# A change to a kernel

A Trainium2 kernel in Tile for eight cores. Each change is traced through the code before it is run; then its result is given, and at the end why.

## The inputs

From the reference program:

~~~python
D_MODEL = 1024
BATCH = 1
SEQ = 512
DEPTH = 1
POOL_WIDTH = D_MODEL // 2
POOL_GROUPS = 4
POOL_GROUP_WIDTH = POOL_WIDTH // POOL_GROUPS
POOL_WINDOWS = (2, 4, 8, 16)
CONV_WIDTH = D_MODEL // 2
CONV_KERNEL = 31
N_BRANCHES = 2
IN_WIDTH = POOL_WIDTH + 2 * CONV_WIDTH + N_BRANCHES * D_MODEL
PEER_HEADS = 8
PEER_KEY_DIM = 256
PEER_HALF_DIM = PEER_KEY_DIM // 2
N_KEYS = 128
N_EXPERTS = N_KEYS * N_KEYS
PEER_TOPK_HALF = 16
PEER_TOPK = 16
PEER_CHUNK = 128
N_MOD = 6
EPS = 1e-6
kernel_name = "hybrid_pool_conformer_peer_adaln"
_drawn_inputs = setup_float32
def setup_float32(seed: int = 0) -> dict:
    key = jax.random.key(0)
    ks = jax.random.split(key, 24)
    def nrm(k, shape, scale):
        return jax.random.normal(k, shape, jnp.float32) * scale
    def gain(k, shape):
        return 1.0 + 0.05 * jax.random.normal(k, shape, jnp.float32)
    L = DEPTH
    return {
        "x": nrm(ks[0], (BATCH, SEQ, D_MODEL), 1.0),
        "c": nrm(ks[1], (BATCH, D_MODEL), 1.0),
        "ada_w": nrm(ks[2], (L, D_MODEL, N_MOD * D_MODEL), 0.5 * D_MODEL ** -0.5),
        "ada_b": nrm(ks[3], (L, N_MOD * D_MODEL), 0.01),
        "norm1_g": gain(ks[4], (L, D_MODEL)),
        "w_in": nrm(ks[5], (L, D_MODEL, IN_WIDTH), D_MODEL ** -0.5),
        "b_in": nrm(ks[6], (L, IN_WIDTH), 0.01),
        "pool_w": nrm(ks[7], (L, POOL_GROUPS, POOL_GROUP_WIDTH, POOL_GROUP_WIDTH), POOL_GROUP_WIDTH ** -0.5),
        "pool_scale": gain(ks[8], (L, POOL_WIDTH)),
        "pool_up": nrm(ks[9], (L, POOL_WIDTH, D_MODEL), POOL_WIDTH ** -0.5),
        "dw_kernel": nrm(ks[10], (L, CONV_KERNEL, CONV_WIDTH), CONV_KERNEL ** -0.5),
        "dw_bias": nrm(ks[11], (L, CONV_WIDTH), 0.01),
        "conv_ln_g": gain(ks[12], (L, CONV_WIDTH)),
        "conv_ln_b": nrm(ks[13], (L, CONV_WIDTH), 0.01),
        "conv_out": nrm(ks[14], (L, CONV_WIDTH, D_MODEL), CONV_WIDTH ** -0.5),
        "w_out": nrm(ks[15], (L, D_MODEL, D_MODEL), D_MODEL ** -0.5),
        "norm2_g": gain(ks[16], (L, D_MODEL)),
        "w_query": nrm(ks[17], (L, D_MODEL, PEER_HEADS * PEER_KEY_DIM), D_MODEL ** -0.5),
        "sub_keys_1": nrm(ks[18], (L, N_KEYS, PEER_HALF_DIM), PEER_HALF_DIM ** -0.5),
        "sub_keys_2": nrm(ks[19], (L, N_KEYS, PEER_HALF_DIM), PEER_HALF_DIM ** -0.5),
        "expert_u": nrm(ks[20], (L, N_EXPERTS, D_MODEL), D_MODEL ** -0.5),
        "expert_v": nrm(ks[21], (L, N_EXPERTS, D_MODEL), PEER_HEADS ** -0.5),
        "final_g": gain(ks[22], (D_MODEL,)),
    }
def setup_float32(seed=0):
    import zlib
    import numpy as np
    out = dict(_drawn_inputs(seed))
    spreads = {}
    factors = {'ada_b': 5.793,
     'norm1_g': 4.995,
     'b_in': 32.221,
     'pool_scale': 6.507,
     'dw_bias': 53.14,
     'conv_ln_g': 48.409,
     'conv_ln_b': 64.0,
     'norm2_g': 22.096}
    for name, (base, spread) in spreads.items():
        noise = np.random.default_rng([zlib.crc32(name.encode()), seed]).standard_normal(out[name].shape)
        drawn = base * np.exp(spread * noise) if base else spread * noise
        out[name] = __import__('jax').numpy.asarray(drawn.astype(out[name].dtype))
    for name, factor in factors.items():
        out[name] = (out[name] * factor).astype(out[name].dtype)
    return out
def setup_inputs():
    return {k: jnp.asarray(v).astype(jnp.bfloat16) for k, v in setup_float32(0).items()}
~~~

## The kernel

This version passes the check below. Parts that the changes do not touch are left out, as marked.

~~~python
from contextlib import ExitStack
import concourse.bass as bass
from concourse import mybir
F32 = mybir.dt.float32
BF = mybir.dt.bfloat16
I32 = mybir.dt.int32
U16 = mybir.dt.uint16
ALU = mybir.AluOpType
ACTF = mybir.ActivationFunctionType
AX = mybir.AxisListType
G8 = [list(range(8))]
P = 128
NOSYNC = mybir.DependencyInfo(mybir.DependencyClass.NoSync, mybir.DependencyReason.SCHED_ONLY)
SYNC = mybir.DependencyInfo(mybir.DependencyClass.Sync, mybir.DependencyReason.DATA)
class InOrder:
    def __init__(self, tc, eng):
        self._tc, self._eng, self._last = tc, eng, None
    def __getattr__(self, name):
        f = getattr(self._eng, name)
        def call(*a, **k):
            r = f(*a, **k)
            if self._last is not None:
                self._tc.add_manual_dep(r.ins, self._last, NOSYNC, reason="program order")
            self._last = r.ins.name
            return r
        return call
def input_shard_spec():
    m = ("core_a", "core_b", "hbm")
    return {"expert_u": (None, m, None), "expert_v": (None, m, None)}
def bc(ap, shape, axis):
    return ap.unsqueeze(axis).to_broadcast(shape)
def exchange(tc, *jobs):
    with tc.collective(replica_groups=G8, shared_outs=[j[0] for j in jobs], sems=len(jobs)) as cc:
        incs = [cc.remote_dma_broadcast_einops(o, i, remote_sem=sem, **kw) for sem, (o, i, kw) in zip(cc.sems, jobs)]
        for sem, inc, (o, i, kw) in zip(cc.sems, incs, jobs):
            cc.wait_inc(sem, inc, acquire=[o])
def kernel(tc, ins, outs):
    nc = tc.nc
    V, S, PE, GP = InOrder(tc, nc.vector), InOrder(tc, nc.scalar), InOrder(tc, nc.tensor), nc.gpsimd
    SP = InOrder(tc, nc.sync)
    D = {k: ins[k] for k in ins}
# ... lines 42 to 45 left out
    def load(out, in_, depth=3, after=None):
        d = SP.dma_start(out=out, in_=in_)
        if depth and len(window) >= depth:
            tc.add_manual_dep(d.ins, window[-depth].ins.name, SYNC, reason="load window")
        if after is not None:
            tc.add_manual_dep(d.ins, after.ins.name, SYNC, reason="load order")
        window.append(d)
        return d
    es = ExitStack()
    with es:
# ... lines 56 to 63 left out
        x_t = pX.tile([P, 4, 1024], BF, name="x_t")
        x3 = D["x"][0].rearrange("(a p u) d -> p a (u d)", p=P, u=2)
        SP.dma_start(out=x_t[:, 0:2, :].rearrange("p u d -> p (u d)"), in_=x3[:, 0, :])
        st1 = sm.tile([P, P], BF, name="st1")
# ... lines 68 to 70 left out
        st2 = sm.tile([P, P], BF, name="st2")
        nc.scalar.dma_start(out=st2[0:56, :].rearrange("r (c p) -> r c p", c=2), in_=bc(D["b_in"][0].rearrange("(r p) -> r p", p=64), [56, 2, 64], 1))
        ada1 = pX.tile([P, 8, 256], BF, name="ada1")
# ... lines 74 to 77 left out
        st3 = sm.tile([P, P], BF, name="st3")
        wz = sm.tile([P, 512], BF, name="wz")
        V.memset(wz[:], 0.0)
        iota_f = const.tile([P, P], F32, name="iota_f")
        GP.iota(iota_f[:], [[1, P]], base=0, channel_multiplier=0, allow_small_or_imprecise_dtypes=True)
        eps = const.tile([P, 1], F32, name="eps")
        GP.memset(eps[:], 1e-6)
        pidx = const.tile([P, 1], F32, name="pidx")
        GP.iota(pidx[:], [[0, 1]], base=0, channel_multiplier=1, allow_small_or_imprecise_dtypes=True)
        nhalf = const.tile([P, 4], F32, name="nhalf")
        GP.memset(nhalf[:], -0.5)
        pi_i = const.tile([P, 1], I32, name="pi_i")
        GP.iota(pi_i[:], [[0, 1]], base=0, channel_multiplier=1)
        id_b = const.tile([P, P], BF, name="id_b")
        V.tensor_scalar(id_b[:], iota_f[:], pidx[:], None, ALU.is_equal)
        warm = sm.tile([P, 1], F32, name="warm")
        S.activation(warm[:], pidx[:], ACTF.Tanh)
        id2 = sm.tile([P, 64], BF, name="id2")
        V.tensor_tensor(id2[:], id_b[:, 0:64], id_b[:, 64:128], ALU.add)
        tapsP = sm.tile([P, 8, 20], F32, name="tapsP")
        GP.memset(tapsP[:], 0.0)
        corr = sm.tile([P, 8, 8], F32, name="corr")
        t1row = sm.tile([P, 8], F32, name="t1row")
# ... lines 101 to 107 left out
        TAPc = sm.tile([P, 2, 16], F32, name="TAPc")
        GP.memset(TAPc[:], 0.0)
        TAPp = sm.tile([P, 2, 9], F32, name="TAPp")
        X = big.tile([P, 15 + 256], BF, name="X")
        GP.memset(X[:, 0:15], 0.0)
        Xp = big.tile([P, 8 + 256], BF, name="Xp")
        GP.memset(Xp[:, 0:8], 0.0)
        xT = big.tile([P, 8, 2, 256], BF, name="xT")
        rd = sm.tile([P, 4, P], BF, name="rd")
        BI = sm.tile([P, 5], F32, name="BI")
        ones512 = const.tile([P, 64], BF, name="ones512")
        GP.memset(ones512[:], 1.0 / 512)
        ones1024 = const.tile([P, P], BF, name="ones1024")
        GP.memset(ones1024[:], 1.0 / 1024)
        ones_b = const.tile([P, P], BF, name="ones_b")
        GP.memset(ones_b[:], 1.0)
        ones_f = const.tile([P, P], F32, name="ones_f")
# ... lines 125 to 128 left out
        rc = sm.tile([P, 8], F32, name="rc")
# ... lines 130 to 133 left out
        ps = ps_es.enter_context(tc.psum_pool(name="ps1", bufs=1))
        def tile_tp():
            return ps.tile([P, 8, P], BF, name="tp", tag="tp", bufs=2)
        wm = ps.tile([P, 512], F32, name="wm")
        def keep_warm(n):
            for _ in range(n):
                PE.matmul(wm[:], lhsT=wz[:, 0:P], rhs=wz[:], start=True, stop=True)
# ... lines 141 to 143 left out
        th = sm.tile([P, 8], F32, name="cth")
        S.activation(th[:], tpc[:, 0, 0:8], ACTF.Tanh, scale=0.5)
        ca = sm.tile([P, 8], F32, name="ca")
        V.scalar_tensor_tensor(ca[:], th[:], 1.0, tpc[:, 0, 0:8], ALU.add, ALU.mult)
        diagp = big.tile([P, 9, 2, 64], BF, name="diagp")
        for o in range(2):
            GP.tensor_tensor(diagp[:, :, o, :], bc(id2[:], [P, 9, 64], 1), bc(TAPp[:, o], [P, 9, 64], 2), ALU.mult)
        ca2 = sm.tile([P, 8, 2], BF, name="ca2")
        V.tensor_scalar(ca2[:, :, 0], ca[:], 0.5, None, ALU.mult)
        V.scalar_tensor_tensor(ca2[:, :, 1], ca[:], 0.5, ca2[:, :, 0], ALU.mult, ALU.subtract)
        def modcols(ada, nj, dst, tag):
            t = ps.tile([P, 4, 2], F32, name=tag, tag="misc", bufs=2)
            for j in range(nj):
                for k in range(8):
                    PE.matmul(t[:, j, :], lhsT=ada[:, k, j * P:(j + 1) * P], rhs=ca2[:, k, :], start=(k == 0), stop=(k == 7))
            return V.tensor_reduce(dst, t[:, 0:nj, :], op=ALU.add, axis=AX.X)
        C = const.tile([P, 64], F32, name="C")
        NG1, AB = C[:, 8:16], C[:, 16:64]
        ss = sm.tile([P, 5], F32, name="ss")
        sqj = [pX.tile([P, 1024], BF, name=f"sqj{i}") for i in range(2)]
        def x_square(a):
            S.activation(sqj[0][:], x_t[:, a, :], ACTF.Square, scale=1.0 / 32, accum_out=ss[:, a:a + 1])
        xtp = []
        def x_tr(a):
            t = ps.tile([P, 8, P], BF, name="tpx", tag="mm", bufs=3)
            xtp.append(t)
            for k in range(8):
                PE.transpose(t[:, k, :], x_t[:, a, k * P:(k + 1) * P], id_b[:])
        def x_evac(a, e):
            (S.copy if e is S else V.tensor_copy)(xT[:, :, a % 2, P * (a // 2):P * (a // 2) + P], xtp[a][:])
# ... lines 174 to 178 left out
        m1own = sm.tile([P, 2], F32, name="m1own")
# ... lines 180 to 184 left out
        M1 = sm.tile([P, 8, 2], F32, name="M1")
        exchange(tc, (M1[:], m1own[:], dict(repeat="R p j -> S p R j")))
        win = pA.tile([P, 8, 512], BF, name="win")
        w3 = D["w_in"][0].rearrange("(k p) n -> p k n", p=P)
        for n, (lo, hi, off, wd) in enumerate(((192, 256, 1024, 64), (64, 128, 512, 64), (0, 64, 0, 64), (256, 512, 1536, 256))):
# ... lines 190 to 196 left out
        poolw = big.tile([P, 8, P], BF, name="poolw")
        load(poolw[0:64], D["pool_w"][0].rearrange("g (h c) d -> c (g h) d", c=64))
        pup = big.tile([P, 4, 1024], BF, name="pup")
        for i in range(2):
            load(pup[:, 2 * i:2 * i + 2, :], D["pool_up"][0].rearrange("(g p) n -> p g n", p=P)[:, 2 * i:2 * i + 2, :])
        cvw = big.tile([P, 4, 1024], BF, name="cvw")
        def load_cv(i, **kw):
            load(cvw[:, 2 * i:2 * i + 2, :], D["conv_out"][0].rearrange("(r p) n -> p r n", p=P)[:, 2 * i:2 * i + 2, :], **kw)
        load_cv(0)
        load_cv(1)
        ada2 = pA.tile([P, 8, 512], BF, name="ada2")
        a2v = D["ada_w"][0][:, bass.ds(sp * 512 + 2048, 512)].rearrange("(k p) n -> p k n", p=P)
        wout = big.tile([P, 8, 1024], BF, name="wout")
        wq = const.tile([P, 8, 256], BF, name="wq")
        keys = const.tile([P, 2, P], BF, name="keys")
        U3 = D["expert_u"][0].rearrange("(a p) d -> p a d", p=P)
        GP = InOrder(tc, nc.gpsimd)
        keep_warm(3)
        x_tr(2)
        tps2 = ps.tile([P, P], BF, name="tps2", tag="misc", bufs=2)
        PE.transpose(tps2[:, 0:88], st2[0:88, :], id_b[0:88, 0:88])
        C2 = sm.tile([P, 88], F32, name="C2")
        DWB, DWK = C2[:, 56:57], C2[:, 57:88]
        x_tr(3)
        a1 = sm.tile([P, 8], F32, name="a1")
        ws = pA.tile([P, 8, 512], BF, name="ws")
        M1f = M1[:].rearrange("p r j -> p (r j)")
        def scale_w(lo, hi):
            V.tensor_tensor(ws[:, :, lo:hi], win[:, :, lo:hi], bc(a1[:], [P, 8, hi - lo], 2), ALU.mult)
        x_square(2)
# ... lines 227 to 232 left out
        sh1 = sm.tile([P, 8], F32, name="sh1")
        GP.tensor_tensor(sh1[:], M1f[:, 0:8], AB[:, 0:8], ALU.add)
        s2 = sm.tile([P, 8, 2], BF, name="s2")
# ... lines 236 to 244 left out
        rsh = sm.tile([P, 4], BF, name="rsh")
# ... lines 246 to 254 left out
        diagc = big.tile([P, 16, 2, 64], BF, name="diagc")
# ... lines 256 to 259 left out
        iota16 = const.tile([P, 2, 16, 16], U16, name="iota16")
        GP.tensor_copy(iota16[:].rearrange("p a b c -> p (a b) c"), bc(iota_f[:, 0:16], [P, 32, 16], 1))
        iota2 = const.tile([P, P, 2], BF, name="iota2")
# ... lines 263 to 266 left out
        def load_u(n=2):
            i = un_n[0]
            un_n[0] += 1
            uns[i] = const.tile([P, 2, 1024], BF, name="un", tag="un", bufs=4)
            load(uns[i][:, 0:n], U3[:, 2 * i:2 * i + n, :])
        LO, HI = slice(0, 64), slice(64, P)
        hi = HI
        mch = [(192, 256), (64, 128), (0, 64), (256, 384), (384, 512)]
        bps = [ps.tile([P, 3, 2], F32, name=f"bp{i}", tag="misc", bufs=2) for i in range(2)]
        bpa = ps.tile([P, 2], F32, name="bpa", tag="tp", bufs=2)
        bcol = sm.tile([P, 5], F32, name="bcol")
        bch = sm.tile([P, 5], F32, name="bch")
        gs = big.tile([P, 8, 2, 64], BF, name="gs")
        def bias_mm(m):
            lo, hi = mch[m]
            for k in range(8):
                for part in ((LO, HI) if m < 3 else (slice(0, P),)):
                    PE.matmul(bpa[part, :] if m == 0 else bps[m // 3][part, m % 3, :], lhsT=win[:, k, lo:hi], rhs=s2[:, k, :], start=(k == 0), stop=(k == 7))
        def bias_pair(col, lo):
            for k in range(8):
                PE.matmul(bps[0][:, col, :], lhsT=win[:, k, lo:lo + P], rhs=s2[:, k, :], start=(k == 0), stop=(k == 7))
        def bias_ev(m0, m1):
            V.tensor_reduce(bcol[:, m0:m1], bps[m0 // 3][:, 0:m1 - m0, :], op=ALU.add, axis=AX.X)
            V.tensor_tensor(bcol[:, m0:m1], bcol[:, m0:m1], BI[:, m0:m1], ALU.add)
            V.tensor_scalar(bch[:, m0:m1], bcol[:, m0:m1], 0.5, None, ALU.mult)
        def proj_mm(m, t=None, ks=range(8)):
            lo, hi = mch[m]
            if t is None:
                t = ps.tile([P, 512], F32, name="pr", tag="mm", bufs=3)
            for k in ks:
                if m < 3:
                    for u, part in enumerate((LO, HI)):
                        PE.matmul(t[part, 0:256], lhsT=ws[:, k, lo:hi], rhs=xT[:, k, u, :], start=(k == 0), stop=(k == 7))
                else:
                    PE.matmul(t[:], lhsT=ws[:, k, lo:hi], rhs=xT[:, k].rearrange("p u j -> p (u j)"), start=(k == 0), stop=(k == 7))
            return t
        def proj_ev(t, r1):
            pf = sm.tile([P, 512], F32, name="pf", tag="pf", bufs=2)[:, 0:r1.shape[1]]
            V.tensor_tensor(pf, t[:, 0:r1.shape[1]], r1, ALU.mult)
            return pf
        bias_mm(0)
        tb_ = proj_mm(0, ks=range(7))
        V.tensor_tensor(rd[:, 3], id_b[:], bc(rsh[:, 3], [P, P], 1), ALU.mult)
        scale_w(0, 64)
        V.tensor_reduce(bcol[:, 0:1], bpa[:], op=ALU.add, axis=AX.X)
        V.tensor_tensor(bcol[:, 0:1], bcol[:, 0:1], BI[:, 0:1], ALU.add)
        V.tensor_scalar(bch[:, 0:1], bcol[:, 0:1], 0.5, None, ALU.mult)
# ... lines 314 to 316 left out
        bpr = sm.tile([P, 2], F32, name="bpr")
        R1p = ps.tile([P, 512], F32, name="R1p", tag="mm", bufs=3)
        for u, part in enumerate((LO, HI)):
            PE.matmul(R1p[part, 0:256], lhsT=ones_b[:, 0:64], rhs=rd[:, u::2, :], start=True, stop=True)
        R1 = sm.tile([P, 256], F32, name="R1")
        S.copy(R1[:], R1p[:, 0:256])
        ta_ = proj_mm(1, ks=range(4))
        proj_mm(1, ta_, range(4, 8))
        pb = proj_ev(tb_, R1[:])
        V.tensor_reduce(bpr[:], bps[0][:, 1:3, :], op=ALU.add, axis=AX.X)
        V.tensor_tensor(bcol[LO, 1:3], bpr[LO], BI[LO, 1:3], ALU.add)
        V.tensor_tensor(bcol[HI, 1:2], bpr[HI, 1:2], BI[HI, 1:2], ALU.add)
        V.tensor_tensor(bcol[HI, 2:3], bpr[HI, 0:1], BI[HI, 2:3], ALU.add)
        thb = sm.tile([P, 256], F32, name="thb", tag="w1")
        S.activation(thb[:], pb, ACTF.Tanh, bias=bch[:, 0:1], scale=0.5)
        tp_ = proj_mm(2)
        bias_mm(3)
        bias_mm(4)
        pa = proj_ev(ta_, R1[:])
        def gate_w(ks):
            for k in ks:
                S.activation(ws[:, k, 256:512], win[:, k, 256:512], ACTF.Copy, scale=a1[:, k:k + 1])
        tb1 = sm.tile([P, 256], F32, name="tb1", tag="w2")
        V.tensor_scalar(tb1[:], thb[:], 1.0, None, ALU.add)
        V.scalar_tensor_tensor(X[:, 15:], pa, bcol[:, 1:2], tb1[:], ALU.add, ALU.mult)
        pp = proj_ev(tp_, R1[:])
        S.activation(Xp[:, 8:], pp, ACTF.Identity, bias=bcol[:, 2:3])
        gate_w(range(4))
        V.tensor_tensor(ws[:, 4:8, 256:512], win[:, 4:8, 256:512], bc(a1[:, 4:8], [P, 4, 256], 2), ALU.mult)
        bias_ev(3, 5)
        GP.tensor_copy(poolw[64:128], poolw[0:64])
        firp = ps.tile([P, 512], F32, name="firp", tag="mm", bufs=3)[:, 0:256]
        firc = wm[:, 0:256]
        fs = ps.tile([P, 8], F32, name="fs", tag="misc", bufs=2)
# ... lines 351 to 354 left out
        zsc, zsp, zc, zp = [big.tile([P, 8, 32], BF, name=n) for n in ("zsc", "zsp", "zc", "zp")]
        zci = S.activation(zsc[:].rearrange("p s j -> p (s j)"), firc, ACTF.Identity, bias=DWB)
        exchange(tc, (zc[:], zsc[:], dict(rearrange="R p S t -> S p R t")))
        for i in range(9):
            PE.matmul(fs[:], lhsT=diagp[:, i].rearrange("p o c -> p (o c)"), rhs=Xp[:, i:i + 8], start=(i == 0), stop=(i == 8))
        for i in range(9):
            PE.matmul(firp, lhsT=diagp[:, i].rearrange("p o c -> p (o c)"), rhs=Xp[:, i:i + 256], start=(i == 0), stop=False)
        fix = sm.tile([P, 8], F32, name="fix")
        fixb = sm.tile([P, 2, 8], BF, name="fixb")
# ... lines 364 to 367 left out
        for i in range(2):
            PE.matmul(firp[:, 0:8], lhsT=id_b[:], rhs=fixb[:, i], start=False, stop=(i == 1))
        V.tensor_copy(zsp[:].rearrange("p s j -> p (s j)"), firp)
        exchange(tc, (zp[:], zsp[:], dict(rearrange="R p S t -> S p R t")))
        load(ada2[:, 0:2, :], a2v[:, 0:2, :], after=zci)
        load(ada2[:, 2:5, :], a2v[:, 2:5, :])
        load(ada2[:, 5:8, :], a2v[:, 5:8, :])
        def load_wo(lo, hi, **kw):
            load(wout[:, lo:hi, :], D["w_out"][0].rearrange("(k p) n -> p k n", p=P)[:, lo:hi, :], **kw)
        load_wo(0, 2)
        load_wo(2, 4)
        load_wo(4, 5)
        ysq = sm.tile([P, 8, 32], BF, name="ysq")
        def token_diag(v, tag):
            d = sm.tile([64, 64], F32, name=tag)
            V.tensor_scalar(d[:], iota_f[0:64, 0:64], pidx[0:64], v, ALU.is_equal, ALU.mult)
            return d
        R1g = sm.tile([P, 512], F32, name="R1g")
        R1q = ps.tile([P, 512], F32, name="R1q", tag="mm", bufs=3)
        for u in range(2):
            PE.matmul(R1q[:, 256 * u:256 * u + 256], lhsT=ones_b[:], rhs=rd[:, u::2, :], start=True, stop=True)
        tps3 = tile_tp()
        PE.transpose(tps3[:, 0, 0:36], st3[0:36, :], id_b[0:36, 0:36])
        C3 = const.tile([P, 36], F32, name="C3")
        PSC, LNG, LNB, NG2, FG = C3[:, 0:4], C3[:, 4:12], C3[:, 12:20], C3[:, 20:28], C3[:, 28:36]
        S.activation(ysq[:], zc[:], ACTF.Square)
        S.copy(R1g[:], R1q[:])
        ltp = ps.tile([64, 2], F32, name="ltp", tag="misc", bufs=2)
        lst = ps.tile([P, 32], F32, name="lst", tag="misc", bufs=2)
        UP = ((slice(0, 32), LO), (slice(32, 64), HI))
        def gate_mm(m, u, t=None):
            lo, hi = mch[m]
            if t is None:
                t = ps.tile([P, 2, 256], F32, name="pr", tag="mm", bufs=3)
            for k in range(8):
                PE.matmul(t[:, u], lhsT=ws[:, k, lo:hi], rhs=xT[:, k, u, :], start=(k == 0), stop=(k == 7))
            return t
        def gate_ev(m, u, t):
            pf = sm.tile([P, 256], F32, name="pfg", tag="pfg", bufs=3)
            V.tensor_tensor(pf[:], t[:, u], R1g[:, 256 * u:256 * u + 256], ALU.mult)
            return pf
        def gate_act(m, u, pf):
            return S.activation(gs[:, :, m - 3, 32 * u:32 * u + 32], pf[:].rearrange("p (s j) -> p s j", j=32), ACTF.Tanh, bias=bch[:, m:m + 1], scale=0.5)
        zsum = sm.tile([P, 32], F32, name="zsum")
        V.tensor_reduce(zsum[:], zc[:].rearrange("p r j -> p j r"), op=ALU.add, axis=AX.X)
        for i, z in enumerate((zc, ysq)):
            for r in range(8):
                for tk, part in UP:
                    PE.matmul(ltp[tk, i:i + 1], lhsT=z[part, r, :], rhs=ones512[part, 0:1], start=(r == 0), stop=(r == 7))
        for tk, part in UP:
            PE.matmul(lst[part, :], lhsT=ones_f[part, 0:64], rhs=zsum[part], start=True, stop=True)
        V.tensor_copy(C3[:], tps3[:, 0, 0:36])
        V.tensor_scalar(C3[:, 4:20], tps3[:, 0, 4:20], 0.5, None, ALU.mult)
        gt3 = gate_mm(3, 0)
        gate_mm(3, 1, gt3)
        mean = sm.tile([P, 32], F32, name="mean")
        S.activation(mean[:], lst[:], ACTF.Copy, scale=1.0 / 512)
        lt = sm.tile([64, 2], F32, name="lt")
        V.tensor_copy(lt[:], ltp[:])
        var = sm.tile([64, 1], F32, name="var")
# ... lines 428 to 430 left out
        lrs = sm.tile([64, 1], F32, name="lrs")
        GP.tensor_tensor(lrs[:], var[:], nhalf[0:64, 0:1], ALU.pow)
        yh = sm.tile([P, 8, 32], F32, name="yh", tag="w1")
        V.tensor_tensor(yh[:], zc[:], bc(mean[:], [P, 8, 32], 1), ALU.subtract)
        V.tensor_tensor(yh[:], yh[:], bc(LNG, [P, 8, 32], 2), ALU.mult)
        pms = sm.tile([P, 4, 64], BF, name="pms")
        lrow = ps.tile([P, 32], F32, name="lrow", tag="misc", bufs=2)
        dl = token_diag(lrs[:], "dlr")
        for tk, part in UP:
            PE.matmul(lrow[part, :], lhsT=ones_f[0:64, 0:64], rhs=dl[:, tk], start=True, stop=True)
        gate_act(3, 0, gate_ev(3, 0, gt3))
        gt4 = [gate_mm(4, u) for u in range(2)]
        pm = [t[:, 0:128].rearrange("p (g t) -> p g t", g=4) for t in (wm, ps.tile([P, 512], F32, name="pm1", tag="tp", bufs=2))]
        for g in range(4):
            for u, (tk, part) in enumerate(UP):
                for r in (2 * g, 2 * g + 1):
                    PE.matmul(pm[u][:, g, :], lhsT=poolw[part, r, :], rhs=zp[part, r, :], start=(r % 2 == 0), stop=(r % 2 == 1))
        V.tensor_tensor(yh[:], yh[:], bc(lrow[:], [P, 8, 32], 1), ALU.mult)
        V.tensor_tensor(yh[:], yh[:], bc(LNB, [P, 8, 32], 2), ALU.add)
        yth = sm.tile([P, 8, 32], F32, name="yth", tag="w2")
        bd = big.tile([P, 4, 64], BF, name="bd")
        pf3 = gate_ev(3, 1, gt3)
        pf4 = gate_ev(4, 0, gt4[0])
        S.activation(yth[:], yh[:], ACTF.Tanh)
        gate_act(3, 1, pf3)
        gate_act(4, 0, pf4)
        for tk, part in UP:
            for o, up in enumerate((LO, HI)):
                V.scalar_tensor_tensor(bd[up, :, tk], yth[part, o::2], 1.0, yh[part, o::2], ALU.add, ALU.mult)
        g4 = gate_act(4, 1, gate_ev(4, 1, gt4[1]))
        for u, (tk, part) in enumerate(UP):
            V.tensor_tensor(pms[:, :, tk], pm[u], bc(PSC, [P, 4, 32], 2), ALU.mult)
        S.activation(warm[:], pidx[:], ACTF.Sqrt)
        m2own = sm.tile([P, 4], F32, name="m2own")
        modcols(ada2, 4, m2own[:], "mod2")
        xown = sm.tile([P, 8, 64], F32, name="xown")
        V.tensor_copy(xown[:].rearrange("p k (u j) -> p k u j", u=2), xT[:, :, :, bass.ds(spv * 32, 32)])
        p16 = const.tile([P, 1], F32, name="p16")
        pd16 = const.tile([P, 1], F32, name="pd16")
        tmpi = const.tile([P, 2], I32, name="tmpi")
# ... lines 471 to 474 left out
        sel16 = const.tile([P, 16], BF, name="sel16")
        V.tensor_scalar(sel16[:], iota_f[:, 0:16], p16[:], None, ALU.is_equal)
        mask16 = const.tile([P, 8, 16], BF, name="mask16")
        V.tensor_scalar(mask16[:], bc(iota_f[:, 0:8], [P, 8, 16], 2), pd16[:], None, ALU.is_equal)
        M2 = sm.tile([P, 8, 4], F32, name="M2")
        gr = big.tile([P, 8, 2, 64], BF, name="gr")
        exchange(tc, (gr[:], gs[:], dict(rearrange="R p S g t -> S p R g t")), (M2[:], m2own[:], dict(repeat="R p j -> S p R j")))
        load_wo(5, 6, after=g4)
        load_wo(6, 8)
# ... lines 484 to 487 left out
        UT = const.tile([P, 8, 16, P], BF, name="UT")
        def u_tr(i, t):
            for k in range(8):
                PE.transpose(t[:, k, :], uns[i // 2][:, i % 2, k * P:(k + 1) * P], id_b[:])
            return t
        def u_ev(i, t, e):
            (S.copy if e == "S" else V.tensor_copy)(UT[:, :, i, :], t[:])
        def blank(name, tag, nj):
            t = wm[:, 0:64 * nj].rearrange("p (j t) -> p j t", j=nj) if tag is None else ps.tile([P, nj, 64], F32, name=name, tag=tag, bufs={"tp": 2, "mm": 3}[tag])[:]
            PE.matmul(t.rearrange("p j t -> p (j t)"), lhsT=wz[:, 0:P], rhs=wz[:, 0:64 * nj], start=True, stop=False)
            return t
        ypc = [blank("ypc0", None, 4), blank("ypc1", "mm", 4)]
        ypp = []
        for hh in range(2):
# ... lines 502 to 504 left out
            t = ps.tile([P, 4, 64], F32, name="ypp", tag="mm", bufs=3)
            ypp.append(t)
            for j in range(4):
                for g in range(4):
                    PE.matmul(t[:, j, :], lhsT=pup[:, g, (4 * hh + j) * P:(4 * hh + j + 1) * P], rhs=pms[:, g, :], start=(g == 0), stop=(g == 3))
        M2s = const.tile([P, 32], F32, name="M2s")
        g1h = sm.tile([P, 8], F32, name="g1h")
        a2 = sm.tile([P, 8], F32, name="a2")
        ta = sm.tile([P, 8, 64], F32, name="ta", tag="tat")
        mg = big.tile([P, 8, 64], BF, name="mg")
        grj = gr[:].rearrange("p r g t -> p (r g) t")
        tb = sm.tile([P, 8, 64], F32, name="tb")
        h2s = lambda c: slice(2 * c, 2 * c + 2)
        def m_a(c):
            V.scalar_tensor_tensor(ta[:, h2s(c)], grj[:, h2s(c), :], 1.0, ypp[c // 2][:, 2 * (c % 2):2 * (c % 2) + 2], ALU.add, ALU.mult)
        def m_b(c):
            V.scalar_tensor_tensor(tb[:, h2s(c)], grj[:, 8 + 2 * c:10 + 2 * c, :], 1.0, ypc[c // 2][:, 2 * (c % 2):2 * (c % 2) + 2], ALU.add, ALU.mult)
        def m_c(c, e):
            e.tensor_tensor(mg[:, h2s(c), :], tb[:, h2s(c)], ta[:, h2s(c)], ALU.add)
# ... lines 524 to 538 left out
        x1n = const.tile([P, 8, 64], F32, name="x1n")
        xsq = sm.tile([P, 8, 64], BF, name="xsq")
        x1a = sm.tile([P, 8, 64], F32, name="x1a", tag="w1")
        WC = (0, 5, 8)
# ... lines 543 to 548 left out
        for j in range(5):
            V.scalar_tensor_tensor(x1n[:, j], wos[0][:, j], g1h[:, j:j + 1], xown[:, j], ALU.mult, ALU.add)
            if j < 3:
                S.activation(x1n[:, 5 + j], wos[1][:, j], ACTF.Copy, scale=g1h[:, 5 + j:6 + j])
        V.tensor_tensor(x1n[:, 5:8], x1n[:, 5:8], xown[:, 5:8], ALU.add)
        for hh in range(2):
            hs = slice(WC[hh], WC[hh + 1])
            S.activation(xsq[:, hs], x1n[:, hs], ACTF.Square)
            GP.tensor_tensor(x1a[:, hs], x1n[:, hs], bc(a2[:, hs], [P, WC[hh + 1] - WC[hh], 64], 2), ALU.mult)
        tpu = lambda: ps.tile([P, 8, P], BF, name="tpu", tag="mm", bufs=3)
        ut = [u_tr(0, tpu()), u_tr(1, tpu())]
        u_ev(0, ut[0], "V")
        r2p = ps.tile([P, 64], F32, name="r2p", tag="misc", bufs=2)
        for k in range(8):
            PE.matmul(r2p[:], lhsT=ones1024[:], rhs=xsq[:, k, :], start=(k == 0), stop=(k == 7))
        v2 = sm.tile([P, 64], F32, name="v2")
        S.activation(v2[:], r2p[:], ACTF.Sqrt, bias=eps[:])
        r2 = sm.tile([P, 64], F32, name="r2")
        V.reciprocal(r2[:], v2[:])
        u_ev(1, ut[1], "S")
        ut += [u_tr(i, tpu()) for i in range(2, 4)]
        ut += [u_tr(4, tile_tp()), u_tr(5, tile_tp())]
        h2 = sm.tile([P, 8, 64], F32, name="h2", tag="w2")
        h2hi = const.tile([P, 8, 64], BF, name="h2hi")
        h2a = [const.tile([P, 8, 2, 64], BF, name=f"h2a{i}") for i in range(4)]
        h2k = lambda k: h2a[k // 2][:, :, k % 2, :]
        for i in range(5):
            if i < 4:
                kk = slice(2 * i, 2 * i + 2)
                V.tensor_tensor(h2[:, kk], x1a[:, kk], bc(r2[:], [P, 2, 64], 1), ALU.mult)
            if i > 0:
                kk = slice(2 * i - 2, 2 * i)
                hop = V.tensor_tensor(h2hi[:, kk], h2[:, kk], bc(M2s[:, 8 + kk.start:8 + kk.stop], [P, 2, 64], 2), ALU.add)
        exchange(tc, *[(h2a[i][:], h2hi[:, 2 * i:2 * i + 2], dict(repeat="R p k t -> S p R k t")) for i in range(4)])
        for i, e in ((2, "S"), (3, "S"), (4, "S"), (5, "V")):
            u_ev(i, ut[i], e)
# ... lines 585 to 591 left out
        late = es.enter_context(tc.sbuf_pool(name="late", bufs=1, side="left", reuse_waits="tile"))
        ps = es.enter_context(tc.psum_pool(name="ps2", bufs=1, reuse_waits="tile"))
        act = late.tile([P, 16, 512], BF, name="act")
        qhi = late.tile([P, 2, 4, 8, 16], BF, name="qhi")
        qlo = late.tile([P, 2, 4, 8, 16], BF, name="qlo")
        qps = [ps.tile([P, 512], F32, name="qp", tag="U", bufs=4) for _ in range(2)]
# ... lines 598 to 601 left out
        keysT = late.tile([P, 2, P], BF, name="keysT")
        tpk = ps.tile([P, 2, P], BF, name="tpk", tag="G", bufs=2)
        for i in range(2):
            PE.transpose(tpk[:, i, :], keys[:, i, :], id_b[:])
        V.tensor_copy(keysT[:], tpk[:])
        for half in range(2):
# ... lines 608 to 614 left out
        vt = pC.tile([P, 16, 1024], BF, name="vt")
        v3 = D["expert_v"][0].rearrange("(a p) d -> p a d", p=P)
        def load_v(i0, i1, **kw):
            for i in range(i0, i1):
                load(vt[:, 2 * i:2 * i + 2, :], v3[:, 2 * i:2 * i + 2, :], **kw)
        st = [dict() for _ in range(4)]
        def scores(q):
            sc2 = ps.tile([P, 2, 2, P], F32, name="sc", tag="S", bufs=1)
            for q2 in range(2):
                for half in range(2):
                    for i, qx in enumerate((qhi, qlo)):
                        PE.matmul(sc2[:, q2, half, :], lhsT=qx[:, half, q + q2].rearrange("p h t -> p (h t)"), rhs=keysT[:, half, :], start=(i == 0), stop=(i == 1))
                st[q + q2]["sc"] = sc2[:, q2]
        def topk(q):
            sc = st[q]["sc"]
            v12 = late.tile([P, 2, 16], F32, name="v12", tag="v12", bufs=2)
            ix = late.tile([P, 2, 16], U16, name="ix", tag="ix", bufs=2)
            s2b = late.tile([P, 2, P], F32, name="s2b", tag="s2b", bufs=2)
            for half in range(2):
                V.max(v12[:, half, 0:8], sc[:, half, :])
            for half in range(2):
                V.match_replace(s2b[:, half, :], v12[:, half, 0:8], sc[:, half, :], -3.0e38)
            for half in range(2):
                V.max(v12[:, half, 8:16], s2b[:, half, :])
            for half in range(2):
                V.max_index(ix[:, half, 0:8], v12[:, half, 0:8], sc[:, half, :])
            cand = late.tile([P, 16, 16], F32, name="cand", tag="cand", bufs=2)
            V.tensor_tensor(cand[:], bc(v12[:, 0, :], [P, 16, 16], 2), bc(v12[:, 1, :], [P, 16, 16], 1), ALU.add)
            cf = cand[:].rearrange("p a b -> p (a b)")
            for half in range(2):
                V.max_index(ix[:, half, 8:16], v12[:, half, 8:16], s2b[:, half, :])
            ixb = late.tile([P, 2, 16], BF, name="ixb", tag="ixb", bufs=2)
            GP.tensor_copy(ixb[:], ix[:])
            tv = late.tile([P, 16], F32, name="tv", tag="tv", bufs=2)
            pos = late.tile([P, 16], U16, name="pos", tag="pos", bufs=2)
            cand2 = late.tile([P, 256], F32, name="cand2", tag="cand2", bufs=2)
            V.max(tv[:, 0:8], cf)
            V.match_replace(cand2[:], tv[:, 0:8], cf, -3.0e38)
            V.max(tv[:, 8:16], cand2[:])
            nm = late.tile([P, 1], F32, name="nm", tag="nm", bufs=2)
            V.tensor_scalar(nm[:], tv[:, 0:1], -0.5, None, ALU.mult)
            V.max_index(pos[:, 0:8], tv[:, 0:8], cf)
            V.max_index(pos[:, 8:16], tv[:, 8:16], cand2[:])
            st[q].update(ixb=ixb, tv=tv, pos=pos, nm=nm)
        def expo(q):
            ex = late.tile([P, 16], F32, name="ex", tag="ex", bufs=2)
            S.activation(ex[:], st[q]["tv"][:], ACTF.Tanh, bias=st[q]["nm"][:], scale=0.5)
            st[q]["ex"] = ex
        def decode(q):
            pos, ixb = st[q]["pos"], st[q]["ixb"]
            ab2 = late.tile([P, 2, 16], U16, name="ab2", tag="ab2", bufs=2)
            V.tensor_scalar(ab2[:, 0, :], pos[:], 4, None, ALU.logical_shift_right)
            V.tensor_scalar(ab2[:, 1, :], pos[:], 15, None, ALU.bitwise_and)
            oh = late.tile([P, 2, 16, 16], BF, name="oh", tag="oh", bufs=2)
            V.tensor_tensor(oh[:], bc(ab2[:], [P, 2, 16, 16], 3), iota16[:], ALU.is_equal)
            V.tensor_tensor(oh[:], oh[:], bc(ixb[:], [P, 2, 16, 16], 2), ALU.mult)
            val = late.tile([P, 3, 16], BF, name="val", tag="val", bufs=2)
            with nc.allow_low_precision("small integers"):
                V.tensor_reduce(val[:, 0:2, :], oh[:], op=ALU.add, axis=AX.X)
            ex = st[q]["ex"]
            den = late.tile([P, 16], F32, name="den", tag="den", bufs=2)
            esum = late.tile([P, 1], F32, name="esum", tag="esum", bufs=2)
            V.tensor_scalar(den[:], ex[:], -1.0, 1.0, ALU.mult, ALU.add)
            V.reciprocal(den[:], den[:])
            V.scalar_tensor_tensor(ex[:], ex[:], 1.0, den[:], ALU.add, ALU.mult, accum_out=esum[:])
            V.reciprocal(esum[:], esum[:])
            V.tensor_scalar(val[:, 2, :], ex[:], esum[:], None, ALU.mult)
            vr = late.tile([P, 3, 16], BF, name="vr", tag="vr", bufs=2)
            exchange(tc, (vr[:].rearrange("p a b -> p (a b)"), val[:].rearrange("p a b -> p (a b)"), dict(rearrange="R (S t) f -> S (R t) f")))
            st[q]["vr"] = vr
        def entry_mask(q):
            vr = st[q]["vr"]
            L = late.tile([P, 3, 8, 16], BF, name="L", tag="L", bufs=2)
            V.tensor_tensor(L[:], bc(vr[:], [P, 3, 8, 16], 2), bc(mask16[:], [P, 3, 8, 16], 1), ALU.mult)
            st[q]["L"] = L
        def entry_pe(q):
            L = st[q]["L"]
            ep = ps.tile([P, 3, 16], F32, name="ep", tag="m", bufs=1)
            for i in range(3):
                PE.matmul(ep[:, i, :], lhsT=L[:, i].rearrange("p h k -> p (h k)"), rhs=sel16[:], start=True, stop=True)
            st[q]["ep"] = ep
        def entry_act(q):
            E_ = late.tile([P, 3, 16], BF, name="E", tag="E", bufs=2)
            S.copy(E_[:], st[q]["ep"][:])
            st[q]["E"] = E_
        def onehots(q, halves=(0, 1)):
            E_ = st[q]["E"]
            if 0 in halves:
                st[q]["A"] = late.tile([P, 8, P, 2], BF, name="A", tag="A", bufs=2)
                st[q]["B"] = late.tile([P, 8, P, 2], BF, name="B", tag="B", bufs=2)
            A, B = st[q]["A"], st[q]["B"]
            for t8 in halves:
                u4 = slice(4 * t8, 4 * t8 + 4)
                ev = lambda i: bc(E_[:, i, 8 * t8:8 * t8 + 8].rearrange("p (a b) -> p a b", b=2), [P, 4, P, 2], 2)
                io = bc(iota2[:], [P, 4, P, 2], 1)
# ... lines 710 to 712 left out
        def gates(q, t4):
            A, B = st[q]["A"], st[q]["B"]
            if t4 == 0:
                st[q]["Gs"] = late.tile([P, 8, 16, 16], BF, name="Gs", tag="Gs", bufs=2)
            Gs = st[q]["Gs"]
            gp = ps.tile([P, 4, P], F32, name="gp", tag="G", bufs=2)
            for u in range(4):
                tt = 4 * t4 + u
                PE.matmul(gp[:, u, :], lhsT=B[:, tt // 2, :, tt % 2], rhs=A[:, tt // 2, :, tt % 2], start=True, stop=True)
            S.copy(Gs[:, :, :, 4 * t4:4 * t4 + 4].rearrange("p s i t -> p t s i"), gp[:].rearrange("p t (s i) -> p t s i", s=8))
            if t4 == 3:
                Gr = late.tile([P, 8, 16, 16], BF, name="Gr", tag="Gr", bufs=3)
                exchange(tc, (Gr[:].rearrange("p r i t -> p r (i t)"), Gs[:].rearrange("p r i t -> p r (i t)"), dict(rearrange="R p S f -> S p R f")))
                st[q]["Gr"] = Gr
        def u_late(i):
            t = ps.tile([P, 8, P], BF, name="tpl", tag="G", bufs=2)
            u_tr(i, t)
            u_ev(i, t, "S")
        def u_stage(i):
            t = ps.tile([P, 512], F32, name="up", tag="U", bufs=4)
            for k in range(8):
                PE.matmul(t[:], lhsT=UT[:, k, i, :], rhs=h2k(k), start=(k == 0), stop=(k == 7))
            S.activation(act[:, i, :], t[:], ACTF.Gelu_apprx_tanh)
        def keep_warm2(n):
            t = ps.tile([P, 512], F32, name="wm2", tag="U", bufs=4)
            for _ in range(n):
                PE.matmul(t[:], lhsT=id_b[:], rhs=act[:, 0, :], start=True, stop=True)
        a4 = act[:].rearrange("p i (r t) -> p i r t", t=64)
        def weigh(q, part=(0, 8)):
            Gr = st[q]["Gr"]
            if part[0] == 0:
                st[q]["W"] = late.tile([P, 16, 8, 16], BF, name="W", tag="W", bufs=2)
                st[q]["Ys"] = late.tile([P, 1024], BF, name="Ys", tag="Ys", bufs=2)
            W = st[q]["W"]
            for i in part:
                V.tensor_tensor(W[:, i:i + 8], Gr[:, :, i:i + 8, :].rearrange("p r i t -> p i r t"), a4[:, i:i + 8, :, 16 * q:16 * q + 16], ALU.mult)
        def v_stage(q, c0, c1, part=(0, 16)):
            W, Ys = st[q]["W"], st[q]["Ys"]
            if part[0] == 0:
                st[q]["yv"] = ps.tile([P, 512], F32, name="yv", tag="U", bufs=4)
            yv = st[q]["yv"][:, 0:c1 - c0]
            for i in range(*part):
                PE.matmul(yv, lhsT=W[:, i].rearrange("p r t -> p (r t)"), rhs=vt[:, i, c0:c1], start=(i == 0), stop=(i == 15))
            if part[1] == 16:
                S.copy(Ys[:, c0:c1], yv)
        ov = outs[0][0].rearrange("(r h t u) d -> u h r t d", h=2, t=16, u=2)
        def swap(qy, qos, cuts=(0, 1024), outs_=((0, 1024),)):
            jobs = []
            if qy is not None:
                Yr = late.tile([P, 1024], BF, name="Yr", tag="Yr", bufs=4)
                st[qy]["Yr"] = Yr
                for c0, c1 in zip(cuts, cuts[1:]):
                    jobs.append((Yr[:, c0:c1], st[qy]["Ys"][:, c0:c1], dict(rearrange="R (S t) f -> S (R t) f")))
            for qo in qos:
                oa = late.tile([P, 1024], BF, name="oa", tag="oa", bufs=2)
                for c0, c1 in outs_:
                    jobs.append((oa[:, c0:c1], st[qo]["od"][:, c0:c1], dict(repeat="R p n -> S (R p) n")))
                st[qo]["oa"] = oa
            exchange(tc, *jobs)
            if qy is None:
                write(qos, outs_)
        def write(qos, outs_=((0, 1024),), qs=(SP, S)):
            for qo in qos:
                for (c0, c1), q_ in zip(outs_, qs):
                    q_.dma_start(out=ov[qo // 2, qo % 2][:, :, c0:c1], in_=st[qo]["oa"][:, c0:c1])
        def fin_a(q, slot=0, n=1, parts=((0, 8, "m"),)):
            Yr = st[q]["Yr"]
            if slot == 0:
                st[q]["fsq"] = late.tile([P, 8, 16 * n], BF, name="fsq", tag="fsq", bufs=2)
                st[q]["x2g"] = late.tile([P, 8, 16 * n], BF, name="x2g", tag="x2g", bufs=2)
            else:
                st[q].update(fsq=st[q - slot]["fsq"], x2g=st[q - slot]["x2g"])
            ts = slice(16 * slot, 16 * slot + 16)
            x2 = late.tile([P, 8, 16], F32, name="x2", tag="x2", bufs=2)
            for lo, hi, tag in parts:
                Fp = ps.tile([P, 8, 16], F32, name="Fp", tag=tag, bufs=1 if tag == "m" else 4)
                cs = slice(lo, hi)
                for cb in range(lo, hi):
                    PE.matmul(Fp[:, cb, :], lhsT=Yr[:, cb * P:(cb + 1) * P], rhs=sel16[:], start=True, stop=True)
                if hi - lo > 2:
                    V.tensor_tensor(x2[:, cs], Fp[:, cs], bc(M2s[:, 24 + lo:24 + hi], [P, hi - lo, 16], 2), ALU.mult)
                    V.tensor_tensor(x2[:, cs], x2[:, cs], x1n[:, cs, 16 * q:16 * q + 16], ALU.add)
                else:
                    for cb in range(lo, hi):
                        V.scalar_tensor_tensor(x2[:, cb], Fp[:, cb], M2s[:, 24 + cb:25 + cb], x1n[:, cb, 16 * q:16 * q + 16], ALU.mult, ALU.add)
                S.activation(st[q]["fsq"][:, cs, ts], x2[:, cs], ACTF.Square)
            if n == 1:
                V.tensor_tensor(st[q]["x2g"][:, :, ts], x2[:], bc(FG, [P, 8, 16], 2), ALU.mult)
            else:
                V.tensor_tensor(st[q]["x2g"][:, :, ts].rearrange("p (f c) t -> p c f t", f=2), x2[:].rearrange("p (c f) t -> p c f t", f=2),
                                bc(FG.rearrange("p (c f) -> p c f", f=2), [P, 4, 2, 16], 3), ALU.mult)
        def fin_b(q, n=1):
            fsq = st[q]["fsq"]
            tk = slice(0, 16 * n)
            fp = ps.tile([32, 1], F32, name="fp", tag="S", bufs=1)
            if q < 3:
                fs1 = late.tile([P, 32], BF, name="fs1", tag="fs1", bufs=2)
                with nc.allow_low_precision("eight squares, then 128 partitions in fp32"):
                    V.tensor_reduce(fs1[:, tk], fsq[:].rearrange("p c t -> p t c"), op=ALU.add, axis=AX.X)
                PE.matmul(fp[tk], lhsT=fs1[:, tk], rhs=ones1024[:, 0:1], start=True, stop=True)
            else:
                for cb in range(8):
                    PE.matmul(fp[tk], lhsT=fsq[:, cb, :], rhs=ones1024[:, 0:1], start=(cb == 0), stop=(cb == 7))
            fv = late.tile([P, 1], F32, name="fv", tag="fv", bufs=2)
            S.activation(fv[tk], fp[tk], ACTF.Sqrt, bias=eps[tk])
            fr = late.tile([P, 1], F32, name="fr", tag="fr", bufs=2)
            V.reciprocal(fr[tk], fv[tk])
            st[q]["fr"] = fr
        oc = outs[0][0].rearrange("(r m u) (c n) -> u c m r n", m=32, u=2, c=4)
        def fin_pair():
            fsq, x2g = st[0]["fsq"], st[0]["x2g"]
            fs4 = late.tile([P, 4, 32], BF, name="fs4")
            with nc.allow_low_precision("eight squares, then 128 partitions in fp32"):
                V.tensor_reduce(fs4[:, 0], fsq[:].rearrange("p c t -> p t c"), op=ALU.add, axis=AX.X)
            V.tensor_copy(fs4[:, 1:4], bc(fs4[:, 0], [P, 3, 32], 1))
            fp = ps.tile([P, 1], F32, name="fp4", tag="S", bufs=1)
            PE.matmul(fp[:], lhsT=fs4[:].rearrange("p c t -> p (c t)"), rhs=ones1024[:, 0:1], start=True, stop=True)
            fv = late.tile([P, 1], F32, name="fv", tag="fv", bufs=2)
            S.activation(fv[:], fp[:], ACTF.Sqrt, bias=eps[:])
            fr = late.tile([P, 1], F32, name="fr", tag="fr", bufs=2)
            V.reciprocal(fr[:], fv[:])
            ot = ps.tile([P, 2, P], BF, name="ot4", tag="G", bufs=2)
            for f in range(2):
                PE.transpose(ot[:, f, :], x2g[:, 4 * f:4 * f + 4, :].rearrange("p c t -> p (c t)"), id_b[:])
            od = late.tile([P, 256], BF, name="od4")
            V.tensor_scalar(od[:], ot[:].rearrange("p f n -> p (f n)"), fr[:], None, ALU.mult)
            oa = late.tile([P, 8, 256], BF, name="oa4")
            exchange(tc, (oa[:], od[:], dict(repeat="R p n -> S p R n")))
            for c in range(4):
                SP.dma_start(out=oc[0, c], in_=oa[32 * c:32 * c + 32])
        def fin_c(q, n=1, split=((0, 3, S), (3, 8, V))):
            x2g, fr = st[q]["x2g"], st[q]["fr"]
            tk = slice(0, 16 * n)
            od = late.tile([32, 1024], BF, name="od", tag="od", bufs=2)
            for lo, hi_, e in split:
                ot = ps.tile([32, 8, P], BF, name="ot", tag="G", bufs=2)
                for cb in range(lo, hi_):
                    PE.transpose(ot[tk, cb, :], x2g[:, cb], id_b[:])
                o, i = od[tk, lo * P:hi_ * P], ot[tk, lo:hi_, :].rearrange("t c n -> t (c n)")
                if e is S:
                    S.activation(o, i, ACTF.Copy, scale=fr[tk, :])
                else:
                    V.tensor_scalar(o, i, fr[tk, :], None, ALU.mult)
            for i in range(n):
                st[q + i]["od"] = od[16 * i:16 * i + 16, :]
        u_stage(0)
        scores(0)
        topk(0)
# ... lines 861 to 918 left out
        rooted = late.tile([P, 1], F32, name="rooted")
        S.activation(rooted[:], pidx[:], ACTF.Sqrt)
        weigh(0, (8,))
        onehots(2, (0,))
# ... lines 923 to 959 left out
        v_stage(3, 512, 768)
        fin_b(2)
        v_stage(3, 768, 1024)
        fin_c(2, split=((0, 4, S), (4, 8, S)))
        swap(3, (2,), (0, 768, 1024))
        fin_a(3, parts=((0, 6, "m"), (6, 8, "U")))
        fin_b(3)
        fin_c(3)
        write((2,), qs=(S,))
        swap(None, (3,), outs_=((0, 512), (512, 1024)))
~~~

## The check

Each version is built for the chip and then run in the instruction-level simulator with its race detector on. The run must end, and the outputs must be finite and agree with the reference within bounds. A version can fail by a data race, a semaphore race, a deadlock, NaN or inf, wrong values, a read of memory that it has not written, or a refusal by the build. The simulator fills memory that was never written with NaN and refuses most reads of bytes that still belong to an earlier tile. Tile gives a tile its slot at its first write; tiles of one tag take their slots in the order in which the code first writes them, while other ready work may be reordered; a deadlock over slots is found when the kernel is built.

## Change 1, to the kernel above

~~~diff
--- before.py
+++ after.py
@@ -765,8 +765,8 @@
                     jobs.append((Yr[:, c0:c1], st[qy]["Ys"][:, c0:c1], dict(rearrange="R (S t) f -> S (R t) f")))
             for qo in qos:
                 oa = late.tile([P, 1024], BF, name="oa", tag="oa", bufs=2)
-                for c0, c1 in outs_:
-                    jobs.append((oa[:, c0:c1], st[qo]["od"][:, c0:c1], dict(repeat="R p n -> S (R p) n")))
+                for c in range(4):
+                    jobs.append((oa[:, 256 * c:256 * c + 256], st[qo]["od"][16 * c:16 * c + 16, :], dict(repeat="R p n -> S (R p) n")))
                 st[qo]["oa"] = oa
             exchange(tc, *jobs)
             if qy is None:
@@ -796,27 +796,23 @@
                     for cb in range(lo, hi):
                         V.scalar_tensor_tensor(x2[:, cb], Fp[:, cb], M2s[:, 24 + cb:25 + cb], x1n[:, cb, 16 * q:16 * q + 16], ALU.mult, ALU.add)
                 S.activation(st[q]["fsq"][:, cs, ts], x2[:, cs], ACTF.Square)
-            if n == 1:
-                V.tensor_tensor(st[q]["x2g"][:, :, ts], x2[:], bc(FG, [P, 8, 16], 2), ALU.mult)
-            else:
-                V.tensor_tensor(st[q]["x2g"][:, :, ts].rearrange("p (f c) t -> p c f t", f=2), x2[:].rearrange("p (c f) t -> p c f t", f=2),
-                                bc(FG.rearrange("p (c f) -> p c f", f=2), [P, 4, 2, 16], 3), ALU.mult)
-        def fin_b(q, n=1):
+            V.tensor_tensor(st[q]["x2g"][:, :, ts].rearrange("p (f c) t -> p c f t", f=2), x2[:].rearrange("p (c f) t -> p c f t", f=2),
+                            bc(FG.rearrange("p (c f) -> p c f", f=2), [P, 4, 2, 16], 3), ALU.mult)
+        def fin_b(q):
             fsq = st[q]["fsq"]
-            tk = slice(0, 16 * n)
-            fp = ps.tile([32, 1], F32, name="fp", tag="S", bufs=1)
+            fp = ps.tile([64, 1], F32, name="fp", tag="S", bufs=1)
             if q < 3:
-                fs1 = late.tile([P, 32], BF, name="fs1", tag="fs1", bufs=2)
+                fs1 = late.tile([P, 16], BF, name="fs1")
                 with nc.allow_low_precision("eight squares, then 128 partitions in fp32"):
-                    V.tensor_reduce(fs1[:, tk], fsq[:].rearrange("p c t -> p t c"), op=ALU.add, axis=AX.X)
-                PE.matmul(fp[tk], lhsT=fs1[:, tk], rhs=ones1024[:, 0:1], start=True, stop=True)
+                    V.tensor_reduce(fs1[:], fsq[:].rearrange("p c t -> p t c"), op=ALU.add, axis=AX.X)
+                PE.matmul(fp[:], lhsT=bc(fs1[:], [P, 4, 16], 1), rhs=ones1024[:, 0:1], start=True, stop=True)
             else:
                 for cb in range(8):
-                    PE.matmul(fp[tk], lhsT=fsq[:, cb, :], rhs=ones1024[:, 0:1], start=(cb == 0), stop=(cb == 7))
+                    PE.matmul(fp[:], lhsT=bc(fsq[:, cb, :], [P, 4, 16], 1), rhs=ones1024[:, 0:1], start=(cb == 0), stop=(cb == 7))
             fv = late.tile([P, 1], F32, name="fv", tag="fv", bufs=2)
-            S.activation(fv[tk], fp[tk], ACTF.Sqrt, bias=eps[tk])
+            S.activation(fv[0:64], fp[:], ACTF.Sqrt, bias=eps[0:64])
             fr = late.tile([P, 1], F32, name="fr", tag="fr", bufs=2)
-            V.reciprocal(fr[tk], fv[tk])
+            V.reciprocal(fr[0:64], fv[0:64])
             st[q]["fr"] = fr
         oc = outs[0][0].rearrange("(r m u) (c n) -> u c m r n", m=32, u=2, c=4)
         def fin_pair():
@@ -840,21 +836,18 @@
             exchange(tc, (oa[:], od[:], dict(repeat="R p n -> S p R n")))
             for c in range(4):
                 SP.dma_start(out=oc[0, c], in_=oa[32 * c:32 * c + 32])
-        def fin_c(q, n=1, split=((0, 3, S), (3, 8, V))):
+        def fin_c(q, split=(S, V)):
             x2g, fr = st[q]["x2g"], st[q]["fr"]
-            tk = slice(0, 16 * n)
-            od = late.tile([32, 1024], BF, name="od", tag="od", bufs=2)
-            for lo, hi_, e in split:
-                ot = ps.tile([32, 8, P], BF, name="ot", tag="G", bufs=2)
-                for cb in range(lo, hi_):
-                    PE.transpose(ot[tk, cb, :], x2g[:, cb], id_b[:])
-                o, i = od[tk, lo * P:hi_ * P], ot[tk, lo:hi_, :].rearrange("t c n -> t (c n)")
+            od = late.tile([64, 256], BF, name="od", tag="od", bufs=2)
+            for f, e in enumerate(split):
+                ot = ps.tile([64, P], BF, name="ot", tag="G", bufs=2)
+                PE.transpose(ot[:], x2g[:, 4 * f:4 * f + 4, :].rearrange("p c t -> p (c t)"), id_b[:])
+                o = od[:, f * P:(f + 1) * P]
                 if e is S:
-                    S.activation(o, i, ACTF.Copy, scale=fr[tk, :])
+                    S.activation(o, ot[:], ACTF.Copy, scale=fr[0:64])
                 else:
-                    V.tensor_scalar(o, i, fr[tk, :], None, ALU.mult)
-            for i in range(n):
-                st[q + i]["od"] = od[16 * i:16 * i + 16, :]
+                    V.tensor_scalar(o, ot[:], fr[0:64], None, ALU.mult)
+            st[q]["od"] = od
         u_stage(0)
         scores(0)
         topk(0)
@@ -960,7 +953,7 @@
         v_stage(3, 512, 768)
         fin_b(2)
         v_stage(3, 768, 1024)
-        fin_c(2, split=((0, 4, S), (4, 8, S)))
+        fin_c(2)
         swap(3, (2,), (0, 768, 1024))
         fin_a(3, parts=((0, 6, "m"), (6, 8, "U")))
         fin_b(3)
~~~

### Trace

1. The diff, hunk by hunk.
- `swap`: the output jobs become four per `qo`, job c sending `od[16c:16c+16, :]` into `oa[:, 256c:256c+256]`. `outs_` no longer shapes jobs and only reaches `write`.
- `fin_a`: the permuted `x2g` write now serves n=1 too.
- `fin_b`: `n` is dropped; `fp` is [64, 1] on tag "S", `fs1` is [P, 16] with a default tag, and `lhsT` becomes a broadcast [P, 4, 16]. `fv` and `fr` use rows 0 to 63.
- `fin_c`: `od` becomes [64, 256]. Two `ot` tiles [64, P] on tag "G" take one transpose each. `split` is a pair of engines.
- The tail call becomes `fin_c(2)`, so its second half moves from S to V.

2. Layout of `x2g` at n=1. The tile is [P, 8, 16] and `ts` is 0:16. The destination view `"p (f c) t -> p c f t", f=2` places (c, f, t) at index 4f + c, with steps 16 for c, 64 for f and 1 for t. The source `"p (c f) t"` takes block 2c + f. Block 0 goes to index 0, block 1 to 4, block 5 (c=2, f=1) to 6, and block 7 to 7. The gain view pairs FG's column 2c + f with the same element. All eight indices are filled once. The output and both inputs are SBUF operands with three dims behind the partition, innermost step 1 except for the zero-step gain. They share start partition 0, so the quadrant rule for two SBUF inputs is met.

3. Does the pair for q 0 and 1 still match? With n=2, `ts` is 0:16 or 16:32 and the retained statement is exactly the former else branch. `fin_pair` transposes `x2g[:, 4 * f:4 * f + 4, :]` as before. Its callers are left out; the diff leaves every unseen call unchanged.

4. Transposes. For f=0 the input is `x2g[:, 0:4, :]`, contiguous [128, 64], giving `ot` [64, 128] whose row 16c + t holds block 2c. For f=1 it holds block 2c + 1. Output is BF from BF, 128 elements, unit step, an even count from a bank start. The Trainium skill's PSUM page says that 2-byte transposes write pairs as whole words and land correctly under exactly those conditions. `ot` is written whole before it is read whole.

5. Scaling. `od[:, f * P:(f + 1) * P]` gets columns 0:128 from S and 128:256 from V. Both read PSUM, legal for both, with one PSUM tensor input and the scalar `fr[0:64]` in SBUF. So row 16c + t, column 128f + n, is output column 256c + 128f + n of token t. That equals the slice `oa[:, 256 * c:256 * c + 256]`: c=0 gives 0:256, c=2 gives 512:768, c=3 gives 768:1024. No column is missed or doubled.

6. Which value scales row 16c + t? With `bc(fs1[:], [P, 4, 16], 1)` the stationary column 16c + t is token t's sum for every c. `ones1024[:, 0:1]` contracts 128 partitions, so `fp[16c + t]` is token t's mean square. Sqrt with `eps[0:64]` fills `fv[0:64]`; the reciprocal fills `fr[0:64]`; `fin_c` reads precisely those 64 rows. The unwritten upper half is never read here.

7. The q=3 branch. `fsq[:, cb, :]` is [P, 16] and is repeated four times. `start` holds at cb=0 only and `stop` at cb=7, all into one [64, 1] column. The first clears the bits of the bank in quadrants 0 and 1, and the next seven add. Tag "S" has one buffer, so no other live tile's accumulation group shares that bank. The sum covers 8 × 128 = 1024 features, matching 1/1024.

8. Is a stationary operand with a repeated dim legal? It is an SBUF read with partition dim 128, then [0, 4] and [1, 16], 64 columns. The SBUF page describes an operand as a start plus step/count pairs, dim 0 alone selecting partitions; this fits. Fast weight load needs 128 weights, so its column-step range does not enter. The builder already takes a three-dim moving operand, `rhs=rd[:, u::2, :]`, against a flat output. No printed `lhsT` is three-dim, and `fin_pair` flattens an explicit copy. The Trainium skill does not say that a zero step is refused in weights, so whether the builder flattens this shape stays a residual risk, not a demonstrated fault.

9. `fs1` without a tag or `bufs` takes one slot from the pool's `bufs=1`. The tail calls it with q=2, while q=3 takes the other branch. A further unseen call would merely wait for the earlier matmul to release it. The bf16 reduction remains inside `allow_low_precision`. SBUF growth: `od` falls from 2048 to 512 bytes per partition per slot, and `fs1` shrinks too.

10. Slots of "G": q=2 takes two `ot` tiles, q=3 two more. The third waits until the S read of the first or the V read of the second has freed a slot; those reads need their transposes, `fr` of q=2 and what S and V were given before them. `fin_b(2)` is issued before `fin_c(2)`, so nothing in that chain waits on a later tile. "S" likewise passes from q=2's `fp` to q=3's once Sqrt has read it. No cycle appears.

11. V now evacuates the second half at q=2 in place of S. The two engines read separate `ot` tiles, and two live PSUM tiles never share a bank. S and V write disjoint columns of `od`, and every job reads both halves, so its access of `od` creates dependencies on both writers.

12. Exchange counts. `swap(3, (2,), (0, 768, 1024))` now has two Y jobs and four output jobs: `sems=6`. The last swap has four. `exchange` zips one semaphore to each job and waits each `inc` with `acquire=[o]`. Earlier printed use reaches four (`h2a`). Could six exceed a limit? The core has 256 semaphores, of which some are reserved; no per-collective cap is stated. No two jobs share a counter.

13. Destination rows. `"R p n -> S (R p) n"` has p=16, so sender R writes partitions 16R to 16R+15 on each receiver; with R=7 that is 112 to 127. The source starting at 16c is a DMA operand confined to dim 0. The four column ranges are disjoint in `oa`.

14. Do the writes wait for enough? `write((2,), qs=(S,))` reads 0:1024, covering all four acquires. The last writes read 0:512 and 512:1024 and each overlaps two acquired ranges. `oa` has two slots, for q=2 and q=3, so neither use has to reclaim the other's bytes. `od` also has two slots, so q=3 never overwrites q=2's remote source.

15. Weighing. Layout, row scales, slots and waits all agree, and no fault was traced. The riskiest new access is the zero-step `lhsT=bc(fsq[:, cb, :], [P, 4, 16], 1)`; its 64 columns match `fp[:]` of [64, 1], and the operand form permits it. A refusal of that shape, or of six semaphores, would be met first if anything fails. The forecast is a pass.

Verdict before the run: it passes the check (chance of passing: 79 in 100).

### Result

The version was refused by the build.

~~~text
AssertionError: matmul: the stationary operand (lhsT) lowers to [[16, 128], [0, 4], [1, 16]], which must be a [K, M] pattern with exactly one free dimension (got 3 dims including the partition dim); slice or rearrange lhsT so its free dims merge (the compiler back end: "RHS AP can only have one free dimension")
~~~

## Trying a fix

The message says that a matmul's `lhsT` lowers to [[16, 128], [0, 4], [1, 16]], while only one free dimension is allowed. The partition step 16 and count 128 belong to `fs1`, a [P, 16] tile; [0, 4], [1, 16] come from `bc(fs1[:], [P, 4, 16], 1)` in `fin_b`, the line of the change at fault. A step of 0 cannot merge with the 16 columns behind it. `lhsT=bc(fsq[:, cb, :], [P, 4, 16], 1)` for q=3 has the same two free dimensions, with a partition step of 128. Both need four real copies, 64 adjacent columns, since `fp` must still hold each token's sum in rows 16c + t. `fin_pair` already does so with `fs4`. Repeating inside `fin_b` keeps `fin_a` and the squares as they are.

~~~diff
--- before.py
+++ after.py
@@ -803,11 +803,14 @@
             fp = ps.tile([64, 1], F32, name="fp", tag="S", bufs=1)
             if q < 3:
-                fs1 = late.tile([P, 16], BF, name="fs1")
+                fs1 = late.tile([P, 4, 16], BF, name="fs1")
                 with nc.allow_low_precision("eight squares, then 128 partitions in fp32"):
-                    V.tensor_reduce(fs1[:], fsq[:].rearrange("p c t -> p t c"), op=ALU.add, axis=AX.X)
-                PE.matmul(fp[:], lhsT=bc(fs1[:], [P, 4, 16], 1), rhs=ones1024[:, 0:1], start=True, stop=True)
+                    V.tensor_reduce(fs1[:, 0], fsq[:].rearrange("p c t -> p t c"), op=ALU.add, axis=AX.X)
+                V.tensor_copy(fs1[:, 1:4], bc(fs1[:, 0], [P, 3, 16], 1))
+                PE.matmul(fp[:], lhsT=fs1[:].rearrange("p c t -> p (c t)"), rhs=ones1024[:, 0:1], start=True, stop=True)
             else:
+                fs8 = late.tile([P, 8, 4, 16], BF, name="fs8")
+                V.tensor_copy(fs8[:], bc(fsq[:], [P, 8, 4, 16], 2))
                 for cb in range(8):
-                    PE.matmul(fp[:], lhsT=bc(fsq[:, cb, :], [P, 4, 16], 1), rhs=ones1024[:, 0:1], start=(cb == 0), stop=(cb == 7))
+                    PE.matmul(fp[:], lhsT=fs8[:, cb].rearrange("p c t -> p (c t)"), rhs=ones1024[:, 0:1], start=(cb == 0), stop=(cb == 7))
             fv = late.tile([P, 1], F32, name="fv", tag="fv", bufs=2)
             S.activation(fv[0:64], fp[:], ACTF.Sqrt, bias=eps[0:64])
~~~

Both stationary operands now merge to one free dimension of 64, and every row of `fp` receives the same token sums as intended. `fs8` costs 1024 bytes per partition and `fs1` 128, against 3072 saved in the two slots of `od`. The copies read only finished sums (`fs1`) and finished squares (`fs8`), and `fs1` and `fs8` are each allocated once, so no cycle over slots arises. Still untried, because the build stopped earlier, are the six semaphores in one exchange and the sources that start at partition 16c. A pass is the likelier end. Chance of passing: 82 in 100.

The patched version passed the check.

The run confirms that both stationary operands are accepted and that the rest of change 1, six semaphores in one exchange included, passes; the patched version was not run on a chip. The patch cures the fault and keeps the whole change. It adds one VectorE copy per branch. For q=3 that copy reads all of `fsq`, so the first six matmuls no longer depend on the first part's squares alone. The 64 columns of each operand need one constant step, not adjacency: the printed `lhsT=B[:, tt // 2, :, tt % 2]` has a step of 2 and is accepted.

## Why change 1 failed

The rule comes from the message: the matmul builder wants a stationary operand that is a [K, M] pattern whose free dimensions merge into one. Before the change each of these operands was a plain slice, `fs1[:, tk]` or `fsq[:, cb, :]`, with one run of columns per partition. The build stops at its first refusal, so that the `fsq` operand falls under the same rule is read from its shape; no run tested it alone.

On a chip. The build refuses this version, so no program exists and nothing reaches a chip.

The trace in hindsight. Step 8 went wrong. It found the right operand form and named the builder's flattening as a residual risk, but ruled "this fits" from the general operand form and from `rhs=rd[:, u::2, :]`. That is a moving operand and shows nothing about weights. The printed code held the warning that the step itself noted: `fin_pair` copies with `V.tensor_copy(fs4[:, 1:4], ...)` and flattens before its matmul, and the printed multi-dimensional `lhsT` views, such as `L[:, i].rearrange("p h k -> p (h k)")`, are merged to one free dimension. A copy where a broadcast view would do points to a limit on `lhsT`.

Step 7 took the repeated operand as given and checked its accumulation flags and its sum; the message does not contradict what it says of those. Step 15 matched the 64 columns to `fp[:]` and concluded that "the operand form permits it", which the message contradicts, although it ranked a refusal of this shape or of six semaphores first among the risks. The six semaphores of step 12 are settled by the patched version, which leaves those jobs alone and passes.

To carry over. When a change hands a matmul a broadcast or sliced view as `lhsT`, write out its step/count list and check that the free dimensions merge into one; a zero-step dimension before a unit-step one does not. A multi-dimensional `rhs` is no precedent for `lhsT`.
